# A change to a kernel

A Trainium2 kernel in Tile. Each change is traced through the code before it is run; then its result is given, and at the end why.

## The inputs

From the reference program:

~~~python
D_MODEL = 1024
BATCH = 1
SEQ = 1024
DEPTH = 2
N_MIXERS = 2
N_A_LAYERS = (DEPTH + 1) // 2
N_B_LAYERS = DEPTH // 2
RMS_EPS = 1e-6
LRU_WIDTH = D_MODEL
LRU_HEADS = 4
LRU_BLOCK = LRU_WIDTH // LRU_HEADS
CONV_WIDTH = 4
LRU_C = 8.0
RWKV_HEAD = 64
RWKV_HEADS = D_MODEL // RWKV_HEAD
DECAY_LORA = 64
AAA_LORA = 64
GATE_LORA = 128
RWKV_GN_EPS = 64e-5
MEM_LEN = 256
MEM_HEADS = 4
MEM_HEAD_DIM = D_MODEL // MEM_HEADS
D_FF = 4 * D_MODEL
kernel_name = "hybrid_rglru_rwkv7_memxattn"
~~~

The reference program's inputs, by name, type and shape:

~~~text
x: float32 [1, 1024, 1024]
mem: float32 [1, 256, 1024]
ln_gains: float32 [2, 6, 1024]
mem_norm: float32 [1024]
a_conv_w: float32 [1, 4, 1024]
a_conv_b: float32 [1, 1024]
a_w_in: float32 [1, 1024, 2048]
a_b_in: float32 [1, 2048]
a_gate_w: float32 [1, 2, 4, 256, 256]
a_gate_b: float32 [1, 2, 4, 256]
a_lambda: float32 [1, 1024]
a_w_out: float32 [1, 1024, 1024]
a_b_out: float32 [1, 1024]
b_mu: float32 [1, 6, 1024]
b_w_rkv: float32 [1, 3, 1024, 1024]
b_w0: float32 [1, 1024]
b_w1: float32 [1, 1024, 64]
b_w2: float32 [1, 64, 1024]
b_a0: float32 [1, 1024]
b_a1: float32 [1, 1024, 64]
b_a2: float32 [1, 64, 1024]
b_g1: float32 [1, 1024, 128]
b_g2: float32 [1, 128, 1024]
b_k_k: float32 [1, 1024]
b_k_a: float32 [1, 1024]
b_r_k: float32 [1, 16, 64]
b_gn_g: float32 [1, 1024]
b_gn_b: float32 [1, 1024]
b_w_o: float32 [1, 1024, 1024]
c_w_q: float32 [2, 1024, 1024]
c_w_kv: float32 [2, 1024, 2048]
c_w_o: float32 [2, 1024, 1024]
m_w_up: float32 [2, 1024, 4096]
m_w_down: float32 [2, 4096, 1024]
~~~

## The kernel

This version passes the check below. Parts that the changes do not touch are left out, as marked.

~~~python
from contextlib import ExitStack, contextmanager
import concourse.bass as bass
import concourse.tile as tile
from concourse import mybir
from concourse.masks import make_identity
F32 = mybir.dt.float32
F32R = mybir.dt.float32r
AF = mybir.ActivationFunctionType
ALU = mybir.AluOpType
AX = mybir.AxisListType
PSUM = bass.MemoryType.PSUM
DRAM = bass.MemoryType.DRAM
BUFS = {"u": 45}
LATE = 2
FETCH = (0, 2)
HALVES = 6
START = (1, 2, 2)
UP = (2, 2)
DOWN = (2, 2)
DSUMS = {"t1": ((0, 0), (0, 1), (0, 0)), "t2": ((0, 0), (1, 1), (0, 0)),
         "t3": ((0, 1), (1, 1), (0, 1)), "t4": ((1, 0), (1, 0), (0, 0))}
ROOM = {"w": 2}
D = 1024
KT = 8
EPS = 1e-6
class Nothing:
    def __getattr__(self, name):
        return self
    def __getitem__(self, key):
        return self
    def __call__(self, *a, **k):
        return self
    def __iter__(self):
        return iter([self, self])
class Net:
    def __init__(self, ctx, tc, I, plan=None):
        self.rec = plan is None
        self.plan = [] if self.rec else plan
        self.taken = self.loaded = self.split_done = 0
        self.raws, self.parts, self.rows = {}, {}, {}
        self.later, self.between = [], []
        self.depth, self.ahead = 2, 3
# ... lines 43 to 49 left out
        self.cpool = ctx.enter_context(tc.tile_pool(name="cp", bufs=1))
        self.up = ctx.enter_context(tc.tile_pool(name="up", bufs=1))
        self.zp = ctx.enter_context(tc.tile_pool(name="zp", bufs=1))
        self.sp = ctx.enter_context(tc.tile_pool(name="sp", bufs=24))
        self.pstack = None
        self.psum_layout(4, 0)
        self.dp = ctx.enter_context(tc.tile_pool(name="dp", bufs=1, space=DRAM))
# ... lines 57 to 67 left out
    def pin(self, ins):
        return self.tc.keep_in_program_order(ins)
    @contextmanager
    def behind(self):
        with ExitStack() as stack:
            if not self.rec:
                last = {i.engine: i for i in self.nc.cur_bb.bb.instructions}
                for i in last.values():
                    stack.enter_context(self.tc.issue_after(i))
            yield
    def nm(self, s):
        self.n += 1
        return f"{s}{self.n}"
    def const(self, shape, name):
        return self.cpool.tile(shape, F32, name=name, tag=name)
    def unit(self, dt=F32, tag="u"):
        return self.up.tile([128, 1024], dt, name=self.nm(tag), tag=tag, bufs=BUFS[tag])
    def half_big(self, shape, dt=F32):
        return self.zp.tile([128] + shape, dt, name=self.nm("z"), tag="z", bufs=2)
    def big(self, shape=(8, 512)):
        return [self.half_big(list(shape)) for _ in range(2)]
    def small(self, n=4):
        return self.sp.tile([128, 4], F32, name=self.nm("s"), tag="s")[:, :n]
    def psum_layout(self, two, one):
        if self.rec:
            self.pp = self.pq = Nothing()
            return
        if self.pstack is not None:
            self.pstack.close()
        self.pstack = self.ctx.enter_context(ExitStack())
        pool = lambda n, b: self.pstack.enter_context(self.tc.tile_pool(name=self.nm(n), bufs=b, space=PSUM))
        self.pp = pool("pp", two) if two else None
        self.pq = pool("pq", one) if one else None
    def psum(self):
        return self.pp.tile([128, 1024], F32, name=self.nm("p"), tag="p")
    def bank(self):
        return self.pq.tile([128, 512], F32, name=self.nm("q"), tag="q")
    def dram(self, shape, dt=F32):
        n = self.nm("d")
        return self.dp.tile(shape, dt, name=n, tag=n)
# ... lines 108 to 113 left out
        def add(name, ap, n):
            nonlocal pos
            rows.append((ap.rearrange("a (k p) -> (a k) p", p=128), pos, n * 8))
            self.coli[name] = pos
            pos += n * 8
# ... lines 119 to 134 left out
    def cols_fill(self, queue, upto):
        nc = self.nc
        t = self.unit()
        start = self.col_rows[0][1]
        o = 0
        while self.col_rows and self.col_rows[0][1] + self.col_rows[0][2] <= upto:
            ap, pos, n = self.col_rows.pop(0)
            queue.dma_start(t[o:o + n, 0:128], ap)
            o += n
        p = self.part()
        nc.tensor.transpose(p[:, :o], t[:o, 0:128], self.ident[:o, :o])
        nc.vector.tensor_copy(self.colt[:, start:start + o], p[:, :o])
    def col(self, name, k):
        i = self.coli[name] + k
        return self.colt[:, i:i + 1]
    def colv(self, name, n=8):
        i = self.coli[name]
        return self.colt[:, i:i + n]
    def bcast(self, row):
        t = self.unit()
        self.nc.sync.dma_start(t, row.partition_broadcast(128))
        return t
    def split(self, src, h=None, l=None, view=None, eng=None):
        h = self.unit(F32R) if h is None else h
        l = self.unit(F32R) if l is None else l
        hv, lv = (h, l) if view is None else (view(h), view(l))
        self.nc.scalar.copy(hv, src)
        (eng or self.nc.vector).tensor_tensor(lv, src, hv, ALU.subtract)
        return h, l
    def load(self, desc):
        kind, w = desc[0], desc[1]
        dma = self.nc.sync.dma_start
        if kind == "d":
            v = w.rearrange("(j e p) (n c) -> e n p j c", e=2, p=128, n=2)
            raw = {}
            for e, n in ((0, 0), (1, 0), (0, 1), (1, 1)):
                raw[e, n] = [self.unit() for _ in range(2)]
                for i, t in enumerate(raw[e, n]):
                    dma(t.rearrange("p (j c) -> p j c", j=2), v[e, n, :, 2 * i:2 * i + 2, :])
            return raw
        if kind == "a":
            two = [self.unit() for _ in range(2)]
            for i, t in enumerate(two):
                dma(t.rearrange("p (j c) -> p j c", j=2), self.spill[w][:, desc[2], 2 * i:2 * i + 2, :])
            return two
        if kind == "b":
            return None
        if kind == "w":
            two = [self.unit() for _ in range(2)]
            for i, t in enumerate(two):
                f = (2 * desc[2] + i) * 128
                dma(t.rearrange("p (k f) -> p k f", f=128), w[:, f:f + 128].rearrange("(k p) f -> p k f", p=128))
            return two
        raw = self.unit()
        if kind == "f":
            dma(raw.rearrange("p (k f) -> p k f", f=128), w.rearrange("(k p) f -> p k f", p=128))
        elif kind == "k":
            n = 128 // len(w)
            for i, r in enumerate(w):
                dma(raw[i * n:i * n + n], r)
        elif kind == "g":
            for g in range(2):
                dma(raw[:, g * 512:g * 512 + 512].rearrange("p (k j) -> p k j", k=2),
                    w[g].rearrange("(k p) j -> p k j", p=128))
        elif kind == "v":
            dma(raw.rearrange("p (k f) -> p k f", f=256), w.rearrange("(k p) f -> p k f", p=128))
        return raw
# ... lines 202 to 214 left out
    def within(self, i, j, room):
        return j < len(self.plan) and sum(ROOM.get(e[0], 1) for e in self.plan[i + 1:j + 1]) <= room
    def advance(self, i):
        while self.split_done < self.loaded and self.within(i, self.split_done, self.depth):
            j = self.split_done
            raw = self.raws.pop(j)
            kind = self.plan[j][0]
            if kind == "w":
                self.parts[j] = raw, self.split(raw[0])
            elif kind == "d":
                self.parts[j] = self.rows[self.plan[j][2]] = raw
            elif kind == "a":
                self.parts[j] = [self.split(t) for t in raw]
            elif kind == "b":
                self.parts[j] = self.combine_d(*self.plan[j][1:])
            else:
                self.parts[j] = self.split(raw)
            self.split_done += 1
    def part(self):
        return self.bank() if self.pq is not None else self.psum()[:, 0:512]
    def halves(self):
        if self.pq is not None:
            return [self.bank() for _ in range(2)]
        p = self.psum()
        return [p[:, 0:512], p[:, 512:1024]]
    def wf(self, w, f):
        return self.take(("f", w[:, f * 128:f * 128 + 128]))
    def wk(self, rows):
        return self.take(("k", rows if isinstance(rows, list) else [rows]))
    def mm3(self, o, a, b, first, last, **kw):
        ah, al = a
        bh, bl = b
        mm = self.nc.tensor.matmul
        mm(o, ah, bh, start=first, stop=False, **kw)
        mm(o, ah, bl, start=False, stop=False, **kw)
        mm(o, al, bh, start=False, stop=last, **kw)
    def rstd(self, src, junk, n=D, eps=EPS, ss=None):
        nc = self.nc
        if ss is None:
            ss = self.small(1)
            nc.scalar.activation(junk, src, AF.Square, accum_out=ss)
        v = self.small(1)
        nc.gpsimd.tensor_scalar(v, ss, 1.0 / n, eps, ALU.mult, ALU.add)
        r = self.small(1)
        nc.gpsimd.tensor_tensor(r, v, self.nhalf[:, :1], ALU.pow)
        return r
    def prenorm_tile(self, x):
        o = self.unit()
        r = self.rstd(x, o)
        self.nc.vector.tensor_scalar(o, x, r, None, ALU.mult)
        return o
    def half(self, n=512, tiles=None):
        m = 1024 // n
        c = KT // m
        tiles = [self.unit(F32R) for _ in range(2 * c)] if tiles is None else tiles
        h, l = tiles[:c], tiles[c:]
        at = lambda t, k: t[k // m][:, (k % m) * n:(k % m) * n + n]
        return [(at(h, k), at(l, k)) for k in range(KT)]
# ... lines 273 to 292 left out
    def combine_in(self, xs, hf, g, B):
        nc = self.nc
        raw = B.setdefault("raw", {})
        for k in range(KT):
# ... lines 297 to 303 left out
            nc.scalar.activation(t[:, o], p, AF.Copy, scale=self.colt[:, g + k:g + k + 1])
        def parts(name, ts, big=False):
            if big:
                z = self.half_big([4, 1024], F32R)
                st = [z[:, i, :] for i in range(4)]
            else:
                st = [self.unit(F32R) for _ in range(4)]
            for i, t in enumerate(ts):
                self.split(t, st[i], st[2 + i])
            at = lambda o, k: st[o + k // 2][:, (k % 2) * 512:(k % 2) * 512 + 512]
            B[name] = [(at(0, k), at(2, k)) for k in range(4)]
# ... lines 315 to 352 left out
    def combine_d(self, name, g):
        f = self.rows[g]
        if name in DSUMS:
            o, x, y = DSUMS[name]
            for i in range(2):
                self.nc.gpsimd.tensor_tensor(f[o][i], f[x][i], f[y][i], ALU.subtract)
            return [self.split(f[o][0]), self.split(f[o][1], eng=self.nc.gpsimd)]
        return [self.split(t) for t in f[{"b11": (0, 0), "b21": (1, 0), "b22": (1, 1)}[name]]]
    def product(self, o, a, b, first, last):
        h, l = a
        for k in range(4):
            ks = slice(k * 128, k * 128 + 128)
            self.mm3(o, (h[:, ks], l[:, ks]), b[k], first and k == 0, last and k == 3, skip_group_check=True)
    def cphase(self, w, n, B, func, evac, ahead=2):
        nc = self.nc
        a, b = slice(0, 512), slice(512, 1024)
        st = {}
        def begin(i):
            two, first = self.take(("w", w, i))
            h, l = first
            x, z = self.part(), self.part()
            c0, c1 = self.unit(), self.unit()
            self.product(x, (h[:, a], l[:, a]), B["b11"], True, False)
            nc.scalar.copy(c0[:, a], x)
            self.product(z, (h[:, b], l[:, b]), B["b21"], True, True)
            nc.vector.tensor_add(c0[:, a], c0[:, a], z)
            st[i] = x, c0, c1, two, first
        def finish(i):
            x, c0, c1, two, first = st[i]
            st[i] = x, [], c0, c1, self.combine_w(two, first)
        def p6(x, y, c0, c1, A):
            self.product(x, A["s2"], B["t2"], False, False)
            nc.scalar.copy(c0[:, b], x)
        def p5(x, y, c0, c1, A):
            y.append(self.part())
            self.product(y[0], A["s1"], B["t1"], True, False)
            nc.scalar.copy(c1[:, b], y[0])
        def p7(x, y, c0, c1, A):
            self.product(x, A["s3"], B["t3"], False, False)
            nc.vector.tensor_add(c1[:, b], c1[:, b], x)
        def p3(x, y, c0, c1, A):
            self.product(y[0], A["s4"], B["b22"], False, True)
            nc.vector.tensor_add(c0[:, b], c0[:, b], y[0])
        def p4(x, y, c0, c1, A):
            self.product(x, A["a22"], B["t4"], False, True)
            nc.scalar.activation(c1[:, a], x, func)
        def end(i):
            c0, c1 = st.pop(i)[2:4]
            nc.scalar.activation(c0, c0, func)
            nc.scalar.activation(c1[:, b], c1[:, b], func)
            behind.append(evac(i, c0, c1))
        behind = []
        def rest():
            while behind:
                behind.pop(0)()
        def together(two, mid=lambda: None):
            for i in two:
                if i == n - 1:
                    self.depth, self.ahead = 0, 0
                begin(i)
                finish(i)
            mid()
            for step in (p5, p6, p7, p3, p4):
                for i in two:
                    step(*st[i])
            for i in two:
                end(i)
        together(range(ahead), self.catch_up)
        for i in range(ahead, n - 2):
            begin(i)
            finish(i)
            rest()
            for step in (p6, p5, p7, p3, p4):
                step(*st[i])
            end(i)
        together(range(n - 2, n), rest)
        return rest
    def fphase(self, w, fs, x, evac, spread=False):
        for i in range(0, len(fs), 2):
            pair = fs[i:i + 2]
            ws = [self.wf(w, f) for f in pair]
            ps = [self.psum() for _ in pair]
            for hf in range(2):
                turns = [(k, j) for k in range(KT) for j in range(len(pair))]
                for k, j in turns if spread else sorted(turns, key=lambda t: t[1]):
                    (wh, wl), p = ws[j], ps[j]
                    ks = slice(k * 128, k * 128 + 128)
                    s = slice(hf * 512, hf * 512 + 512)
                    self.mm3(p[:, s], (wh[:, ks], wl[:, ks]), x[hf][k], k == 0, k == KT - 1)
                    if hf and self.between:
                        self.between.pop(0)()
                self.catch_up()
            for f, p in zip(pair, ps):
                evac(f, p)
    def tile_of(self, z):
        return lambda tt: z[tt // 4][:, :, (tt % 4) * 128:(tt % 4) * 128 + 128]
    def tphase(self, rows, z, post):
        zs = {}
        def zsplit(tt):
            if tt < 8:
                zs[tt] = self.split(z(tt), view=lambda t: t.rearrange("p (k t) -> p k t", t=128))
# ... lines 454 to 467 left out
    def catch_up(self):
        while self.later:
            self.later.pop(0)()
    def tail(self, grow, xsrc, xdst, nextg, raw=None, last=False, combine=False):
        nc = self.nc
        gb = self.bcast(grow)
        st = {"xs": []}
        xt = {} if combine else []
        mlp = last or raw is not None
        def turn(xs, hf):
            if combine:
                return self.combine_in(xs, hf, nextg, xt)
            xt.append(self.transpose_in(xs, nextg, None if raw is None else (lambda k: raw[hf][:, k, :])))
        todo, held = {}, {}
        def fetch(tt):
            if tt < 8 and tt not in held:
                held[tt] = self.unit()
                nc.sync.dma_start(held[tt], xsrc[tt * 128:tt * 128 + 128, :])
        def first(tt, src, ss):
# ... lines 487 to 491 left out
            def second():
# ... lines 493 to 506 left out
                def third():
                    nc.vector.tensor_scalar(o, x, rn, None, ALU.mult)
                    st["xs"].append(o)
                    if tt % 4 == 3:
                        self.later.append(lambda xs=st["xs"]: turn(xs, tt // 4))
                        st["xs"] = []
                todo[tt, 2] = third
            todo[tt, 1] = second
        def post(tt, src, ss=None):
            self.catch_up()
            first(tt, src, ss)
            for t, n in ((tt - 1, 1), (tt - 2, 2)) + (((tt, 1), (tt - 1, 2), (tt, 2)) if tt == 7 or mlp and tt == 3 else ()):
                if (t, n) in todo:
                    todo.pop((t, n))()
        return post, xt
    def head(self, x, g, raw=None, beside=(0, 0)):
        xt = []
        ts = [self.unit() for _ in range(8)]
        for i, t in enumerate(ts):
            self.nc.sync.dma_start(t, x[i * 128:i * 128 + 128, :])
        for hf in range(2):
            xs = [self.prenorm_tile(t) for t in ts[hf * 4:hf * 4 + 4]]
            self.memkv(0, beside[hf])
            xt.append(self.transpose_in(xs, g, None if raw is None else (lambda k: raw[hf][:, k, :])))
        return xt
    def lncol(self, layer, i):
        return self.coli["ln"] + (layer * 6 + i) * 8
    def rglru_cols(self):
# ... lines 535 to 547 left out
        nc.vector.tensor_scalar(self.gbh, self.colv("gate_b", 16), 0.5, None, ALU.mult)
    def rglru(self, xt, post):
        nc, I = self.nc, self.I
        self.rglru_cols()
# ... lines 552 to 555 left out
        def u_head(hd):
            def evac(f, p):
                k = f - 8
                u = self.unit()
                nc.scalar.activation(u, p, AF.Identity, bias=self.col("b_in", f))
                c = self.unit()
                cw = lambda tap: self.col("conv_w", tap * 8 + k)
                nc.vector.tensor_scalar(c, u, cw(3), self.col("conv_b", k), ALU.mult, ALU.add)
                for s in (1, 2, 3):
                    nc.vector.scalar_tensor_tensor(c[:, s:], u[:, :1024 - s], cw(3 - s), c[:, s:], ALU.mult, ALU.add)
                conv[k] = (c, *self.split(c))
            self.fphase(w_in, [8 + 2 * hd, 9 + 2 * hd], xt, evac)
        def g_head(hd):
            wh, wl = self.take(("g", I["a_gate_w"][0, :, hd]))
# ... lines 570 to 600 left out
        def y_tiles(fs):
            def evac(f, p):
                y = self.unit()
                nc.scalar.activation(y, p, AF.Gelu_apprx_tanh, bias=self.col("b_in", f))
                ys[f] = y
            self.fphase(w_in, fs, xt, evac)
        def mix(f):
            y, h = ys.pop(f), hs.pop(f)
            for hf in range(2):
                s = slice(hf * 512, hf * 512 + 512)
                nc.vector.tensor_mul(z[hf][:, f, :], y[:, s], h[:, s])
# ... lines 612 to 620 left out
        def post_b(tt, p):
            t = self.unit()
            nc.vector.tensor_add(t, p, bb)
            post(tt, t)
        w = I["a_w_out"][0]
        self.tphase([w[k * 128:k * 128 + 128, :] for k in range(KT)], self.tile_of(z), post_b)
    def memory(self):
        nc, I = self.nc, self.I
        ts = self.mem
        self.mtd = self.dram([4, 128, 1024])
        self.kvd = [self.dram([8, 128, 512]) for _ in range(2)]
        self.kv_done = [0, 0]
        self.kv_store = None
        tiles = [self.unit(F32R) for _ in range(4)]
        self.mt = self.half(256, tiles)
        self.transpose_in([self.prenorm_tile(t) for t in ts], self.coli["mem_norm"], dst=self.mt)
        self.mt_tiles = tiles
    def memory_out(self):
        for i, t in enumerate(self.mt_tiles):
            self.pin(self.nc.sync.dma_start(self.mtd[i], t.bitcast(F32)))
    def memory_again(self):
        tiles = [self.unit(F32R) for _ in range(4)]
        for i, t in enumerate(tiles):
            self.nc.gpsimd.dma_start(t, self.mtd[i])
        self.mt = self.half(256, tiles)
# ... lines 646 to 671 left out
    def kv_flush(self):
        if self.kv_store is not None:
            d, t = self.kv_store
            self.pin(self.nc.sync.dma_start(d, t[:, 0:512]))
            self.kv_store = None
    def kv_load(self, layer):
# ... lines 678 to 689 left out
        return kt, vt
    def xattn(self, layer, xt, post):
        nc, I = self.nc, self.I
        q = {}
        def evac(f, p):
            q[f] = self.split(p)
# ... lines 696 to 698 left out
        kt, vt = self.kv_load(layer)
        self.fphase(I["c_w_q"][layer], list(range(8)), xt, evac)
        kt, vt = [[self.split(t) for t in x] for x in (kt, vt)]
        z = self.big()
        def scores(hd, hf):
            p = self.psum()
            for i in range(4):
                tt = hf * 4 + i
                ts = slice(tt * 128, tt * 128 + 128)
                for j in range(2):
                    f = 2 * hd + j
                    ks = slice((f % 4) * 256, (f % 4) * 256 + 256)
                    qh, ql = q[f]
                    kh, kl = kt[f // 4]
                    self.mm3(p[:, i * 256:i * 256 + 256], (qh[:, ts], ql[:, ts]), (kh[:, ks], kl[:, ks]), j == 0, j == 1)
            mx = self.small(4)
            nc.vector.tensor_reduce(mx, p.rearrange("p (i m) -> p i m", m=256), op=ALU.max, axis=AX.X)
# ... lines 716 to 726 left out
        def flip(e):
            p = self.psum()
            for mt in range(2):
                for i in range(4):
                    nc.tensor.transpose(p[:, mt * 512 + i * 128:mt * 512 + i * 128 + 128],
                                        e[:, i * 256 + mt * 128:i * 256 + mt * 128 + 128], self.ident)
            return self.split(p)
        def values(hd, hf, pt):
            ph, pl = pt
            p = self.psum()
            for j in range(2):
                c = slice(hd * 256 + j * 128, hd * 256 + j * 128 + 128)
                for mt in range(2):
                    s = slice(mt * 512, mt * 512 + 512)
                    vh, vl = vt[mt]
                    self.mm3(p[:, j * 512:j * 512 + 512], (vh[:, c], vl[:, c]), (ph[:, s], pl[:, s]), mt == 0, mt == 1)
            nc.scalar.copy(z[hf][:, 2 * hd:2 * hd + 2, :], p.rearrange("p (j t) -> p j t", t=512))
# ... lines 744 to 754 left out
    def mlp(self, layer, xt, raw, post, late=None):
# ... lines 756 to 759 left out
        def out(i, c0, c1):
# ... lines 761 to 765 left out
            def sums():
                r11, r21 = [half(c0)[:, e] for e in range(2)]
                r12, r22 = [half(c1)[:, e] for e in range(2)]
                st = [self.unit() for _ in range(2)]
                s1, s2, s3, s4 = [half(t)[:, e] for t in st for e in range(2)]
                tt = nc.gpsimd.tensor_tensor
                tt(s1, r21, r22, ALU.add)
                tt(s2, s1, r11, ALU.subtract)
                nc.gpsimd.dma_start(to[:, 3:5], half(st[0]))
                tt(s3, r11, r21, ALU.subtract)
                tt(s4, r12, s2, ALU.subtract)
                nc.gpsimd.dma_start(to[:, 5:7], half(st[1]))
            return sums
        self.depth, self.ahead = UP
        self.psum_layout(0, 8)
        rest = self.cphase(up, 16, xt, AF.Relu, out)
        self.depth, self.ahead = DOWN
        acc = self.big((4, 1024))
        raw += [t.rearrange("p t (k c) -> p (t k) c", c=512) for t in acc]
# ... lines 785 to 792 left out
        W = lambda g: self.take(("d", down[g * 1024:g * 1024 + 1024, :], g))
        W(0)
        for g in range(4):
# ... lines 796 to 798 left out
            for n, (name, qa, qb, bank, begins, ends, to) in enumerate(steps):
                if n == 5 and g < 3:
                    W(g + 1)
                A = self.take(("a", g, qa))
                B = self.take(("b", qb, g))
# ... lines 804 to 808 left out
                        at = slice((j % 2) * 512 + p * 128, (j % 2) * 512 + p * 128 + 128)
                        bt = slice((j % 2) * 512, (j % 2) * 512 + 512)
                        self.mm3(o, [t[:, at] for t in A[j // 2]], [t[:, bt] for t in B[j // 2]],
                                 begins and j == 0, ends and j == 3, skip_group_check=True)
                    for e, s, new in to:
                        to_ = acc[e][:, p, s]
                        if new and g == 0:
                            nc.scalar.copy(to_, o)
                        else:
                            nc.vector.tensor_add(to_, to_, o)
                    if g == 3 and name == "p3":
                        post(p, acc[0][:, p, :])
                    if g == 3 and name == "p7" and layer == 1 and p == 3:
                        sq = [self.small(1) for _ in range(2)]
                        nc.scalar.activation(self.unit()[:, right], acc[1][:, 3, right], AF.Square, accum_out=sq[0])
                    if g == 3 and name == "p4":
                        if layer == 1 and p == 3:
                            nc.scalar.activation(self.unit()[:, left], acc[1][:, 3, left], AF.Square, accum_out=sq[1])
                            nc.gpsimd.tensor_tensor(sq[0], sq[0], sq[1], ALU.add)
                            post(7, acc[1][:, 3, :], sq[0])
                        else:
                            post(4 + p, acc[1][:, p, :])
                if g == 0 and n == 1:
                    rest()
TURNS = [[f] for f in range(6)] + [[6, 7]]
SL, SO, ST = (2, 5, 8, 9), (2, 5, 8, 9), (5, 8, 12, 13)
ML, ME, MS = range(9, 17), range(10, 18), range(11, 19)
SE = [lambda nc: nc.gpsimd] * 3 + [lambda nc: nc.vector]
MQ = lambda nc, f: nc.sync if f < 4 else nc.gpsimd
DA = (2, 1)
LD = 6
POST = lambda nc: nc.vector
LC = 0.5 * 0.6065306597126334
def rwkv_consts(self):
    nc = self.nc
    c = self.const
    self.omu = c([128, 48], "omu")
    nc.vector.tensor_scalar(self.omu, self.colv("mu", 48), -1.0, 1.0, ALU.mult, ALU.add)
    self.w0h = c([128, 8], "w0h")
    nc.vector.tensor_scalar(self.w0h, self.colv("w0"), 0.5, None, ALU.mult)
    self.a0h = c([128, 8], "a0h")
    nc.vector.tensor_scalar(self.a0h, self.colv("a0"), 0.5, None, ALU.mult)
    self.kah = c([128, 8], "kah")
    nc.vector.tensor_scalar(self.kah, self.colv("k_a"), 0.5, None, ALU.mult)
    self.kam = c([128, 8], "kam")
    nc.vector.tensor_scalar(self.kam, self.colv("k_a"), -1.0, 1.0, ALU.mult, ALU.add)
    self.nkk = c([128, 8], "nkk")
    nc.vector.tensor_scalar(self.nkk, self.colv("k_k"), -1.0, None, ALU.mult)
    self.ind = c([128, 2], "ind")
    nc.gpsimd.memset(self.ind, 0.0)
    nc.gpsimd.memset(self.ind[0:64, 0:1], 1.0)
    nc.gpsimd.memset(self.ind[64:128, 1:2], 1.0)
    self.id64 = c([128, 64], "id64")
    nc.vector.tensor_add(self.id64, self.ident[:, 0:64], self.ident[:, 64:128])
    self.mask1 = c([128, 128], "mask1")
    nc.gpsimd.memset(self.mask1, 1.0)
    self.mask2 = c([128, 64], "mask2")
    nc.gpsimd.memset(self.mask2, 1.0)
    for h in range(2):
        r = slice(h * 64, h * 64 + 64)
        nc.gpsimd.affine_select(self.mask1[r, 0:64], self.mask1[r, 0:64], pattern=[[1, 64]], base=0,
                                channel_multiplier=-1, compare_op=ALU.is_ge, fill=0.0)
        nc.gpsimd.affine_select(self.mask2[r, :], self.mask2[r, :], pattern=[[1, 64]], base=-1,
                                channel_multiplier=-1, compare_op=ALU.is_ge, fill=0.0)
    self.db = c([128, 256], "db")
    self.pc = c([128, 128], "pc")
    self.ones = c([128, 128], "ones")
    nc.gpsimd.memset(self.ones, 0.0)
    for h in range(2):
        nc.gpsimd.memset(self.ones[h * 64:h * 64 + 64, h * 64:h * 64 + 64], 1.0)
def rwkv_make_mix(self, X, i, hf, out, js=range(KT // 2)):
    nc = self.nc
    def parts(m):
        h, l = self.split(m)
        out.extend((h[:, s], l[:, s]) for s in (slice(0, 512), slice(512, 1024)))
# ... lines 884 to 897 left out
def rwkv_lora_weights(self, parts):
# ... lines 899 to 903 left out
    for w, mu, n in parts:
        cs = slice(o, o + n)
        nc.sync.dma_start(rv[:, :, cs], w.rearrange("(k p) c -> p k c", p=128))
        i = self.coli["mu"] + mu * 8
        for dst, m in ((now, self.omu[:, mu * 8:mu * 8 + 8]), (prev, self.colt[:, i:i + 8])):
            nc.vector.tensor_tensor(dst.rearrange("p (k c) -> p k c", c=128)[:, :, cs], rv[:, :, cs],
                                    m.unsqueeze(2).broadcast_to([128, 8, n]), ALU.mult)
        o += n
    return [self.split(t) for t in (prev, now)]
def rwkv_early(self):
    rwkv_consts(self)
    I = self.I
    return rwkv_lora_weights(self, [(I["b_w1"][0], 1, 64), (I["b_a1"][0], 4, 64)])
def rwkv_gate(self):
    return rwkv_lora_weights(self, [(self.I["b_g1"][0], 5, 128)])
def rwkv(self, X, xt, lw_wa, lw_g, post):
# ... lines 920 to 922 left out
    Vd = self.dram([1024, 2, 512])
    XTd = self.dram([128, 8, 1024])
    G1d, G2d = (self.dram([128, 8, 1024]) for _ in range(2))
    Pd = self.dram([1024, 1024])
# ... lines 927 to 938 left out
    for hf in range(2):
        o = hf * 512
        for lw, sh, hid in maps:
            ps = [self.bank() for _ in range(2)]
            for (wh, wl), p in zip(lw, ps):
                for k in range(KT):
                    ks = slice(k * 128, k * 128 + 128)
                    self.mm3(p, (wh[:, ks], wl[:, ks]), xt[hf][k], k == 0, k == KT - 1)
            nc.scalar.copy(sh[:, o:o + 512], ps[0])
            nc.vector.tensor_add(hid[:, o + 1:o + 512], ps[1][:, 1:], sh[:, o:o + 511])
# ... lines 949 to 962 left out
    stmp = [self.sp.tile([128, 256], F32, name=self.nm("w"), tag="w", bufs=2) for _ in range(2)]
# ... lines 964 to 969 left out
    def decay(f):
        cs = slice(f * 128, f * 128 + 128)
        c1 = lambda t: t[:, f:f + 1]
        lw, a = self.unit(), self.unit()
        for t, r, b in ((lw, slice(0, 64), self.w0h), (a, slice(64, 128), self.a0h)):
            for hf in range(2):
                s = slice(hf * 512, hf * 512 + 512)
                p = self.bank()
                self.mm3(p, (wa2[0][r, cs], wa2[1][r, cs]), (hwa[0][r, s], hwa[1][r, s]), True, True)
                nc.scalar.activation(t[:, s], p, AF.Tanh, bias=c1(b), scale=0.5)
        nc.vector.tensor_scalar(lw, lw, -LC, -LC, ALU.mult, ALU.add)
        nc.vector.tensor_scalar(a, a, 0.5, 0.5, ALU.mult, ALU.add)
        IP = self.unit()
        nc.vector.tensor_tensor_scan(IP, d01, lw, 0.0, ALU.mult, ALU.add)
        P = lw
        nc.scalar.activation(P, IP, AF.Exp)
        nc.scalar.activation(IP, IP, AF.Exp, scale=-1.0)
        nc.sync.dma_start(Pd[cs, :], P)
        nc.scalar.copy(self.pc.rearrange("p (c q) -> p c q", q=8)[:, :, f], P[:, 63::64])
        dk[f] = a, P, IP
    def prep_head(f, pk):
        a, P, IP = dk[f]
        at = self.unit()
        nc.scalar.activation(at, pk, AF.Copy, scale=self.nkk[:, f:f + 1])
        nc.vector.tensor_mul(IP, IP, pk)
        dk[f] = a, P, IP, at
# ... lines 996 to 1009 left out
    def prep(f, pk):
        prep_head(f, pk)
        if f < 6:
            prep_rest(f)
        if f == 7:
            rwkv_make_mix(self, X, 0, 0, xr[0], range(2, 4))
            gram(5)
            rwkv_make_mix(self, X, 0, 1, xr[1])
            prep_rest(6)
    def sums(f):
        ps = sm[f] = self.bank()
        for tt in range(8):
            self.between.append(lambda tt=tt: mm(ps[:, tt * 2:tt * 2 + 2], st_k[f][0][:, tt * 128:tt * 128 + 128], self.ind,
                                                 start=True, stop=True))
    def gram(f):
        sq, a, at = st_k.pop(f)
        ps = sm.pop(f)
        d2 = self.sp.tile([128, 16], F32, name=self.nm("d2"), tag="d2", bufs=3)
# ... lines 1028 to 1051 left out
    def solve_load(q):
        sol[q] = L, xt_ = [self.unit() for _ in range(2)]
        (nc.sync if q == 3 else nc.gpsimd).dma_start(L, Ld[q].rearrange("b q h c s t -> (b q h c) (s t)"))
        SE[q](nc).memset(xt_, 0.0)
        SE[q](nc).memset(xt_[:, ::33], 1.0)
    def solve(q):
# ... lines 1058 to 1062 left out
        def one(s):
            n, m = s + 1, 31 - s
            tv = tmp[:, :n * m].rearrange("p (j t) -> p j t", t=m)
            with (self.behind() if q == 3 else ExitStack()):
                eng.tensor_tensor(tv, xv_[:, 0:n, s:s + 1].broadcast_to([128, n, m]),
                                  Lv[:, s:s + 1, s + 1:].broadcast_to([128, n, m]), ALU.mult)
                eng.tensor_tensor(xv_[:, 0:n, s + 1:], xv_[:, 0:n, s + 1:], tv, ALU.add)
# ... lines 1070 to 1074 left out
    def solve_store(q):
        L, xt_ = sol.pop(q)
        nc.scalar.copy(L[0:64].rearrange("p (s j) -> p s j", j=32), xt_[0:64].rearrange("p (j s) -> p s j", s=32))
        nc.sync.dma_start(Xd[q].rearrange("b q h c s t -> (b q h c) (s t)"), xt_)
        nc.sync.dma_start(Xnd[2 * q:2 * q + 2].rearrange("q h c s t -> (q h c) (s t)"), L[0:64])
    def merge_load(f):
        dma = MQ(nc, f).dma_start
        XT = self.unit()
        (nc.vector if f < 4 else nc.gpsimd).memset(XT, 0.0)
        XN = self.unit()
# ... lines 1085 to 1092 left out
    def merge(f):
        XN, XT = mg.pop(f)
# ... lines 1095 to 1113 left out
    def merge_store(f):
        MQ(nc, f).dma_start(XTd[:, f, :], xts.pop(f))
    def aside(step):
        for fn, steps in ((solve_load, SL), (solve, SO), (solve_store, ST), (merge, ME), (merge_load, ML), (merge_store, MS)):
            for i, at in enumerate(steps):
                if at == step:
                    with (self.behind() if fn != solve else ExitStack()):
                        fn(i)
    self.depth, self.ahead = DA
    decay(0)
    for i, fs in enumerate(TURNS):
# ... lines 1125 to 1134 left out
    def early(f):
        ld[f] = self.unit()
        nc.sync.dma_start(ld[f], Pd[f * 128:f * 128 + 128, :])
    def evac_r(f, p):
        r = ld.pop(f)
        nc.vector.tensor_mul(r, r, p)
        nc.sync.dma_start(MVd[:, f, 1, :], r)
    for i, fs in enumerate([[0, 1], [2], [3], [4], [5], [6, 7]]):
        for f in fs:
            early(f)
        if i == 5:
            self.later.append(lambda: rwkv_make_mix(self, X, 3, 0, xv[0], range(3)))
        if i in (1, 2):
            sums(5 + i)
        self.fphase(I["b_w_rkv"][0, 0], fs, xr, evac_r, spread=i == 0)
        if i == 0:
            prep_rest(7)
        if i in (1, 2):
            gram(5 + i)
        aside(len(TURNS) + i)
    rwkv_make_mix(self, X, 3, 0, xv[0], range(3, 4))
    rwkv_make_mix(self, X, 3, 1, xv[1])
    lowr = self.half_big([4, 1024], F32R)
    raw = self.unit()
    nc.sync.dma_start(raw, hgd)
    hg = self.split(raw, lowr[:, 0, :], lowr[:, 1, :])
    raw = self.unit()
    nc.sync.dma_start(raw, I["b_g2"][0])
    g2 = self.split(raw, lowr[:, 2, :], lowr[:, 3, :])
    vk = []
    def evac_v(f, p):
        cs = slice(f * 128, f * 128 + 128)
        vt = self.unit()
        nc.scalar.copy(vt, p)
        pr, kp = ld.pop(f)
        nc.vector.scalar_tensor_tensor(pr, pr, self.col("r_k", f), kp, ALU.mult, ALU.mult)
        if f % 2 == 0:
            vk[:] = [self.unit() for _ in range(2)]
        for e in range(2):
            pt = self.bank()
            for i in range(4):
                tt = e * 4 + i
                nc.tensor.transpose(pt[:, i * 128:i * 128 + 128], vt[:, tt * 128:tt * 128 + 128], self.ident)
            nc.scalar.copy(vk[e].rearrange("p (t h g i) -> p t h g i", h=2, g=2, i=64)[:, :, :, f % 2, :],
                           pt.rearrange("p (t h i) -> p t h i", h=2, i=64))
            if f % 2:
                for h in range(2):
                    nc.sync.dma_start(Vd[e * 512:e * 512 + 512, h, (f - 1) * 64:(f + 1) * 64].rearrange("(t p) i -> p t i", p=128),
                                      vk[e].rearrange("p (t h i) -> p t h i", h=2, i=128)[:, :, h, :])
        g1 = self.unit()
        for e in range(2):
            s = slice(e * 512, e * 512 + 512)
            bp = self.bank()
            mm(bp, self.ones, pr[:, s], start=True, stop=True)
            nc.vector.tensor_mul(vt[:, s], vt[:, s], bp)
            gp = self.bank()
            self.mm3(gp, (g2[0][:, cs], g2[1][:, cs]), (hg[0][:, s], hg[1][:, s]), True, True)
            nc.scalar.activation(g1[:, s], gp, AF.Copy, scale=self.col("gn_g", f))
            nc.vector.scalar_tensor_tensor(vt[:, s], vt[:, s], self.col("gn_b", f), gp, ALU.add, ALU.mult)
        for src, dst in ((g1, G1d), (vt, G2d)):
            for h in range(2):
                nc.sync.dma_start(dst[(f % 2) * 64:(f % 2) * 64 + 64, (f // 2) * 2 + h, :], src[h * 64:h * 64 + 64, :])
    def early(f):
        cs = slice(f * 128, f * 128 + 128)
        ld[f] = [self.unit() for _ in range(2)]
        nc.sync.dma_start(ld[f][0], MVd[:, f, 1, :])
        for h in range(2):
            nc.sync.dma_start(ld[f][1][hr[h], :], STd[hr[h], f, 1 - h, :])
    svv = lambda t: t.rearrange("p (h q i) -> p q h i", q=8, h=2)
    heads = [(q, h) for q in range(4) for h in range(2)]
    cst, prs, z, mvb = {}, {}, [], []
    def load(n):
        if n >= 8:
            return
        ts = slice(n * 128, n * 128 + 128)
        if n < 2:
            mv = self.half_big([8, 2, 2, 128])
            for h in range(2):
                nc.gpsimd.memset(mv[hr[1 - h], :, h, :, :], 0.0)
            mvb.append(mv)
        mv = mvb[n % 2]
        sts = []
        for g in range(2):
            st = self.unit().rearrange("p (e q w t) -> p e q w t", e=2, q=4, w=2)
            for e in range(2):
                es = slice(n * 128 + e * 64, n * 128 + e * 64 + 64)
                nc.sync.dma_start(st[:, e], STd[:, 4 * g:4 * g + 4, :, es])
            sts.append(st)
        for h in range(2):
            for w in range(2):
                nc.sync.dma_start(mv[hr[h], :, h, w, :], MVd[hr[h], :, w, ts])
        xu = self.unit().rearrange("p (q t) -> p q t", t=128)
        nc.sync.dma_start(xu, XTd[:, :, ts])
        pcs = self.unit().rearrange("p (e q t) -> p e q t", e=2, q=8)
        for e in range(2):
            c, cs = 2 * n + e, slice(e * 64, e * 64 + 64)
            cst[c] = dict(st=[t[:, e] for t in sts], mv=mv[:, :, :, :, cs], xt=xu[:, :, cs],
                          pcs=pcs[:, e], pcc=self.pc[:, c * 8:c * 8 + 8].unsqueeze(2), gts=[])
    def load_late(n):
        if n >= 8:
            return
        ts = slice(n * 128, n * 128 + 128)
        svs = []
        for e in range(2):
            sv = self.unit()
            for h in range(2):
                nc.sync.dma_start(sv[hr[1 - h], h * 512:h * 512 + 512], Vd[n * 128 + e * 64:n * 128 + e * 64 + 64, h, :])
            svs.append(svv(sv))
        gs = [self.unit().rearrange("p (k t) -> p k t", t=128) for _ in range(2)]
        for t, d in zip(gs, (G1d, G2d)):
            nc.sync.dma_start(t, d[:, :, ts])
        for e in range(2):
            cst[2 * n + e].update(sv=svs[e], gs=gs)
    def scan_scale(c):
        if c >= 15:
            return
        s = cst[c]
        s["sc"] = self.unit()
        scv = s["sc"].rearrange("p (q w t) -> p q w t", q=8, w=2)
        for g in range(2):
            qs = slice(4 * g, 4 * g + 4)
            nc.gpsimd.tensor_tensor(scv[:, qs], s["st"][g], s["pcc"][:, qs].unsqueeze(3).broadcast_to([128, 4, 2, 64]), ALU.mult)
    def scan_gram(c, groups):
        if c >= 16:
            return
        s = cst[c]
        for g in groups:
            gt = self.unit()[:, 0:768].rearrange("p (q h w) -> p q h w", q=2, h=2)
            pv = self.bank().rearrange("p (q h w) -> p q h w", q=2, h=2)
            for pp in range(2):
                q = 2 * g + pp
                for h in range(2):
                    mm(pv[:, pp, h, :], s["st"][q // 4][:, q % 4].rearrange("p w t -> p (w t)"), s["mv"][:, q, h], start=True, stop=True)
            for h in range(2):
                o = hr[1 - h]
                nc.vector.tensor_tensor(gt[o, :, h, 0:64], pv[o, :, h, 0:64],
                                        self.mask2[o].unsqueeze(1).broadcast_to([64, 2, 64]), ALU.mult)
                nc.scalar.copy(gt[hr[h], :, h, 0:64], s["mv"][hr[h], 2 * g:2 * g + 2, h, 0, :])
            nc.vector.tensor_tensor(gt[:, :, :, 64:128], pv[:, :, :, 64:128],
                                    self.mask1[:, 0:64].unsqueeze(1).unsqueeze(1).broadcast_to([128, 2, 2, 64]), ALU.mult)
            if c < 15:
                if g % 2 == 0:
                    s["tp"] = self.bank().rearrange("p (q h i) -> p q h i", q=4, h=2)
                tp = s["tp"][:, 2 * (g % 2):2 * (g % 2) + 2]
                for pp in range(2):
                    q = 2 * g + pp
                    nc.tensor.transpose(tp[:, pp].rearrange("p h i -> p (h i)"), s["sc"][:, q * 128:q * 128 + 128], self.ident)
                nc.scalar.copy(gt[:, :, :, 128:192], tp)
            s["gts"].append(gt)
    yq = lambda t: t.rearrange("p (q i) -> p q i", i=64)
    over = lambda t: t.unsqueeze(2).broadcast_to([128, 8, 64])
    def post_mean(c):
        s = cst[c]
        s["n"] = mean, var = [self.sp.tile([128, 8], F32, name=self.nm("g8"), tag="g8", bufs=8) for _ in range(2)]
        nc.vector.tensor_reduce(mean, yq(s["y"][:, 0:512]), op=ALU.add, axis=AX.X)
        nc.gpsimd.tensor_scalar(mean, mean, -1.0 / 64, 0.0, ALU.mult, ALU.add)
    def post_var(c):
        s = cst[c]
        y = s["y"]
        mean, var = s["n"]
        nc.vector.tensor_tensor(yq(y[:, 0:512]), yq(y[:, 0:512]), over(mean), ALU.add)
        self.pin(nc.scalar.activation(y[:, 512:1024], y[:, 0:512], AF.Square))
        nc.vector.tensor_reduce(var, yq(y[:, 512:1024]), op=ALU.add, axis=AX.X)
        nc.gpsimd.tensor_scalar(var, var, 1.0 / 64, 64e-5, ALU.mult, ALU.add)
        nc.gpsimd.tensor_tensor(var, var, self.nhalf[:, :8], ALU.pow)
    def post_norm(c):
        s = cst[c]
        y = s["y"]
        mean, var = s["n"]
        POST(nc).tensor_tensor(yq(y[:, 0:512]), yq(y[:, 0:512]), over(var), ALU.mult)
    def flip_out(c):
        s = cst.pop(c)
        y, (g1, g2) = s["y"], s["gs"]
        p = self.part()
        for q in range(4):
            nc.tensor.transpose(p[:, q * 128:q * 128 + 128], y[:, q * 128:q * 128 + 128], self.ident)
        if c % 2 == 0:
            z.append(self.unit().rearrange("p (k t) -> p k t", t=128))
        t = slice((c % 2) * 64, (c % 2) * 64 + 64)
        o = z[-1][:, :, t]
        nc.vector.tensor_mul(o, p.rearrange("p (k t) -> p k t", t=64), g1[:, :, t])
        nc.gpsimd.tensor_add(o, o, g2[:, :, t])
    turns = [[0, 1]] + [[f] for f in range(2, 8)]
    for f in turns[0]:
        early(f)
    for i, fs in enumerate(turns):
        for f in turns[i + 1] if i < 6 else []:
            early(f)
        self.fphase(I["b_w_rkv"][0, 2], fs, xv, evac_v, spread=i == 0)
        aside(len(TURNS) + 6 + i)
        if fs[-1] == LD:
            load(0)
    scan_scale(0)
    scan_gram(0, range(4))
    load_late(0)
    self.depth, self.ahead = 2, 3
    self.psum_layout(0, 8)
    for h in range(2):
        nc.gpsimd.memset(cst[0]["sv"][hr[h], :, h, :], 0.0)
    for c in range(16):
        if c % 2 == 0:
            with (ExitStack() if c else self.behind()):
                load(c // 2 + 1)
                load_late(c // 2 + 1)
        s = cst[c]
        sv, gts, mv, pcc, xtc, pcs = s["sv"], s["gts"], s["mv"], s["pcc"], s["xt"], s["pcs"]
        dbv = self.db[:, 0:128].rearrange("p (q a t) -> p q a t", a=2, t=8)[:, :, c % 2, c // 2:c // 2 + 1]
        gt_of = lambda q: gts[q // 2][:, q % 2]
        W, U, S, wsb = [], [], [], []
        y = self.unit()
        yp = self.bank()
        Y = yp.rearrange("p (q i) -> p q i", i=64)
        for m in range(2):
            ph = self.bank()
            reg = [ph[:, x * 256:x * 256 + 256].rearrange("p (q i) -> p q i", i=64) for x in range(2)]
            W.append(reg[0]); U.append(reg[1]); S.append(reg[0])
            for q, h in heads:
                mm(W[m][hr[h], q, :], gt_of(m * 4 + q)[:, h, 0:64], sv[:, m * 4 + q, h, :], start=True, stop=True)
            w_ = y[:, 512 + m * 256:768 + m * 256].rearrange("p (q i) -> p q i", i=64)
            nc.scalar.copy(w_, W[m])
            wsb.append(w_)
            for q, h in heads:
                mm(Y[hr[h], m * 4 + q, :], mv[:, m * 4 + q, h, 1, :], sv[:, m * 4 + q, h, :],
                   start=(m == 0 and q == 0), stop=False)
            if c < 15:
                for h in range(2):
                    nc.gpsimd.tensor_tensor(pcs[hr[h], m * 4:m * 4 + 4, :], sv[hr[h], m * 4:m * 4 + 4, h, :],
                                            pcc[hr[h], m * 4:m * 4 + 4].broadcast_to([64, 4, 64]), ALU.mult)
        scan_scale(c + 1)
        scan_gram(c + 1, (0, 1))
        if c > 1:
            flip_out(c - 2)
        if c:
            post_var(c - 1)
# ... lines 1369 to 1375 left out
        if c < 15:
            for m in range(2):
# ... lines 1378 to 1380 left out
                for h in range(2):
                    nc.vector.tensor_add(cst[c + 1]["sv"][hr[h], qs, h, :], pcs[hr[h], qs, :], S[m][hr[h]])
        scan_gram(c + 1, (3,))
        if c:
# ... lines 1385 to 1402 left out
def network(net, I, out):
# ... lines 1404 to 1408 left out
    net.cols_fill(net.nc.gpsimd, 256)
    xt = net.head(x[0], net.lncol(0, 0), beside=START[1:])
    net.memory_out()
    net.memkv(0, 8 - sum(START))
    net.cols_fill(net.nc.gpsimd, 328)
    post, nxt = net.tail(g(0, 1), x[0], x[1], net.lncol(0, 2))
    net.rglru(xt, post)
    for l in range(2):
        if l == 1:
            xt = nxt
            post, nxt = net.tail(g(1, 1), x[3], x[4], net.lncol(1, 2))
            rwkv(net, raw, xt, *early, post)
        post, xt = net.tail(g(l, 3), x[3 * l + 1], x[3 * l + 2], net.lncol(l, 4), combine=True)
        net.xattn(l, nxt, post)
        raw = []
        if l == 0:
            post, nxt = net.tail(g(0, 5), x[2], x[3], net.lncol(1, 0), raw=raw)
        else:
            post, nxt = net.tail(g(1, 5), x[5], x[6], None, last=True)
        net.mlp(l, xt, raw, post, [lambda: early.append(rwkv_early(net)), lambda: early.append(rwkv_gate(net))] if l == 0 else None)
def kernel(**inputs):
    import numpy as np
# ... lines 1431 to 1434 left out
    for name in inputs:
        a = np.ascontiguousarray(inputs[name])
        arrays["in_" + name] = a
        I[name] = nc.dram_tensor("in_" + name, a.shape, mybir.dt.from_np(a.dtype), kind="ExternalInput").ap()
    out = nc.dram_tensor("out", (1, 1024, 1024), F32, kind="ExternalOutput").ap()
    dry = Net(None, None, I)
    network(dry, I, out)
    with tile.TileContext(nc, schedule_with_timeline_sim=True) as tc:
        with ExitStack() as ctx:
            network(Net(ctx, tc, I, dry.plan), I, out)
    r = run_bass_kernel_spmd(nc, [arrays], core_ids=[0])
    return r.results[0]["out"]
~~~

## The check

Each version is built for the chip and then run in the instruction-level simulator with its race detector on. The run must end, and the outputs must be finite and agree with the reference within bounds. A version can fail by a data race, a semaphore race, a deadlock, NaN or inf, wrong values, a read of memory that it has not written, or a refusal by the build. The simulator fills memory that was never written with NaN and refuses most reads of bytes that still belong to an earlier tile. Tile gives a tile its slot at its first write; tiles of one tag take their slots in the order in which the code first writes them, while other ready work may be reordered; a deadlock over slots is found when the kernel is built.

## Change 1, to the kernel above

~~~diff
--- before.py
+++ after.py
@@ -836,7 +836,7 @@
 SE = [lambda nc: nc.gpsimd] * 3 + [lambda nc: nc.vector]
 MQ = lambda nc, f: nc.sync if f < 4 else nc.gpsimd
 DA = (2, 1)
-LD = 6
+LD = 3
 POST = lambda nc: nc.vector
 LC = 0.5 * 0.6065306597126334
 def rwkv_consts(self):
@@ -1166,6 +1166,10 @@
         cs = slice(f * 128, f * 128 + 128)
         vt = self.unit()
         nc.scalar.copy(vt, p)
+        if f == 1:
+            self.depth, self.ahead = DA
+            with self.behind():
+                self.advance(self.taken - 1)
         pr, kp = ld.pop(f)
         nc.vector.scalar_tensor_tensor(pr, pr, self.col("r_k", f), kp, ALU.mult, ALU.mult)
         if f % 2 == 0:
@@ -1223,13 +1227,18 @@
         for h in range(2):
             for w in range(2):
                 nc.sync.dma_start(mv[hr[h], :, h, w, :], MVd[hr[h], :, w, ts])
-        xu = self.unit().rearrange("p (q t) -> p q t", t=128)
-        nc.sync.dma_start(xu, XTd[:, :, ts])
         pcs = self.unit().rearrange("p (e q t) -> p e q t", e=2, q=8)
         for e in range(2):
             c, cs = 2 * n + e, slice(e * 64, e * 64 + 64)
-            cst[c] = dict(st=[t[:, e] for t in sts], mv=mv[:, :, :, :, cs], xt=xu[:, :, cs],
+            cst[c] = dict(st=[t[:, e] for t in sts], mv=mv[:, :, :, :, cs],
                           pcs=pcs[:, e], pcc=self.pc[:, c * 8:c * 8 + 8].unsqueeze(2), gts=[])
+    def load_solved(n):
+        if n >= 8:
+            return
+        xu = self.unit().rearrange("p (q t) -> p q t", t=128)
+        nc.sync.dma_start(xu, XTd[:, :, n * 128:n * 128 + 128])
+        for e in range(2):
+            cst[2 * n + e].update(xt=xu[:, :, e * 64:e * 64 + 64])
     def load_late(n):
         if n >= 8:
             return
@@ -1317,16 +1326,19 @@
     turns = [[0, 1]] + [[f] for f in range(2, 8)]
     for f in turns[0]:
         early(f)
+    self.depth, self.ahead = 0, sum(DA)
     for i, fs in enumerate(turns):
         for f in turns[i + 1] if i < 6 else []:
             early(f)
         self.fphase(I["b_w_rkv"][0, 2], fs, xv, evac_v, spread=i == 0)
         aside(len(TURNS) + 6 + i)
         if fs[-1] == LD:
-            load(0)
+            with self.behind():
+                load(0)
     scan_scale(0)
     scan_gram(0, range(4))
     load_late(0)
+    load_solved(0)
     self.depth, self.ahead = 2, 3
     self.psum_layout(0, 8)
     for h in range(2):
@@ -1335,6 +1347,7 @@
         if c % 2 == 0:
             with (ExitStack() if c else self.behind()):
                 load(c // 2 + 1)
+                load_solved(c // 2 + 1)
                 load_late(c // 2 + 1)
         s = cst[c]
         sv, gts, mv, pcc, xtc, pcs = s["sv"], s["gts"], s["mv"], s["pcc"], s["xt"], s["pcs"]
~~~

### Trace

**Step 1. The hunks in order.**
- `LD = 6` becomes `LD = 3`. The early `load(0)` moves to the v turn ending in f=3. It touches tags `u` and `z`, plus DRAM `STd` and `MVd`.
- `evac_v` at f==1 sets `depth, ahead` to `DA` and calls `advance(self.taken - 1)` inside `behind()`. It touches weight split tiles of tag `u`, on scalar and vector.
- `load` loses `xu`. A new `load_solved(n)` loads it from `XTd` and adds key `xt` to two `cst` entries.
- Before the v loop, `depth, ahead = 0, sum(DA)`, that is 0 and 3.
- The early `load(0)` goes inside `behind()`, and `load_solved(0)` follows `load_late(0)`.
- In the chunk loop, `load_solved(c // 2 + 1)` is placed between `load` and `load_late`.

No matmul, PSUM pool or operand shape is altered.

**Step 2. When does `load(0)` now run, and is its data already written?** `TURNS` has 7 entries, so the first phase is steps 0 to 6, the r phase `aside(len(TURNS) + i)` is 7 to 12, and the v phase is 13 to 19. The v turns are [0,1],[2],[3],[4],[5],[6],[7]. The old place is i=5, after `aside(18)`; the new one is i=2, after `aside(15)`.

`load(0)` reads `STd[:, 4*g:4*g+4, :, es]` and `MVd[hr[h], :, w, ts]`, for all eight f. `MVd` with w=1 is written by `evac_r`, over all of 0..7, before the v loop. The writers of `MVd` w=0 and of `STd` are in left-out lines, apparently in `prep_rest`. The last such call is `prep_rest(7)`, at r turn 0, step 7. The v-phase `early(f)` already reads `STd` with no relation to the merge steps. The printed lines show no later writer of either array. On what is printed, the move is behind all writers.

**Step 3. Does the split of `xu` from `load` matter?** `XTd[:, f, :]` is written by `merge_store(f)` at steps `MS = range(11, 19)`. f=4 is stored at step 15, and f=5, 6, 7 at 16, 17, 18. Had `xu` stayed in `load(0)` at step 15, it would have read three planes not yet written in program order. The new `load_solved(0)` stands after the v loop, hence after `aside(19)`. All eight stores precede it in code, and Tile's access tracking makes the DMA wait on their completion. The suspected premature read is closed by that placement.

**Step 4. Is key `xt` present at every use?** The loop reads `s["xt"]` at the top of each c.
- c=0: `load_solved(0)` gave `cst[0]` and `cst[1]` their `xt`. At c=0, `load(1)` creates `cst[2]` and `cst[3]`, and `load_solved(1)` updates them before c=2.
- c=6: `load(4)` creates 8 and 9, which are updated at once.
- c=12: n=7 creates 14 and 15.
- c=14: n=8 returns from all three functions.

`scan_scale(0)` and `scan_gram(0, ...)` run before `load_solved(0)`, and use `st`, `pcc`, `mv`, `sc`, `gts` and `tp` only. `update` does not discard other keys, and `flip_out` pops an entry only two chunks later. The slices match the old ones: ts is n*128 to n*128+128, with e*64 within it.

**Step 5. The `z` slots.** The tag has two. In rwkv, X is the previous mlp's `acc`, both of them. Its last reads are in `rwkv_make_mix(self, X, 3, 1, xv[1])`, before `lowr` is allocated. `lowr` then takes one slot, until `evac_v(7)` has used `hg` and `g2`. `mv` for n=0 takes the second, at step 15 rather than 18. No printed line asks for a `z` tile between those steps. `mv` for n=1 comes at c=0, after `lowr`'s last reader. Size: 8*2*2*128 = 4096 floats, equal to `lowr`. The memsets cover `hr[1-h]` and the DMAs `hr[h]`, so both partition halves of each h are filled.

**Step 6. The lookahead.** With `DA` = (2,1), the last r take could already have split v0 and v1. `take` itself is left out; the test it relies on is `within`. Under depth 0, `within(i, i, 0)` sums an empty slice, so the current weight is still split. Nothing further is.

At f==1 both v0 and v1 have been taken. If `taken` counts takes, `taken - 1` is v1's index, and `advance` with depth 2 splits v2 (sum 1) and v3 (sum 2). Both are raw already, because 0+3 covers v2 to v4 from v1. The loop stops at `self.split_done < self.loaded` in any case, so `raws.pop(j)` cannot meet an unloaded entry. Even an off-by-one would only alter how far ahead splitting goes.

In the dry run no raw should be loaded, so `advance(-1)` would find 0 < 0 and do nothing; `behind` skips itself under `rec`. The plan's order is unchanged, since no `take` moved.

**Step 7. Can the `u` slots deadlock?** There are 45. At turn 0 the weights are 2*2 split plus 3 raws = 7, where formerly 4+4+1 = 9; pressure falls there. After f=1 it returns to the old rule.

From step 15 two `st` tiles are added; `pcs` has no write until c=0 and so no slot. At i=3: `xv` 4 tiles of h and l per half, 16 in all; current weight 2, two splits 4, a raw 1; `ld` 4; `vt`, `g1`, `vk` 4; the tail's `gb` 1; the merge pipeline about 5 to 7 (its body is partly unseen); `st` 2. That is about 39 to 41. At i=6 the new set has one tile fewer than before, since `xu` comes later. The total is not exact, but it stays below 45.

**Step 8. Does `behind()` add a cycle?** It adds edges from newly traced instructions to the last earlier instruction of the same engine. For `advance` these are scalar copies behind `nc.scalar.copy(vt, p)` and vector subtractions behind an earlier vector op. For `load(0)` they are sync DMAs and gpsimd memsets behind earlier ones. All edges point backwards in code order, as slot order does. A cycle would need an earlier instruction that waits for a later one, for instance for its slot, and nothing printed shows such a cycle.

**Step 9. Slot order after the loop.** `xu` for n=0 is now first written after `sc`, `gts`, `sv` and `gs`. The set live at c=0 is the same as before. The later `memset(cst[0]["sv"][hr[h], :, h, :], 0.0)` touches `sv` only, whose other half comes from `load_late(0)`, and is unaffected. New operands are plain DMA from DRAM into SBUF on the sync queue, which the Trainium skill's DMA page names for simple loads.

**Step 10. Weighing.** No certain fault was found. The riskiest new access is the early `load(0)` read of `STd` and `MVd`, closed by `prep_rest(7)` and `evac_r` preceding the v loop. The read of `XTd` is closed by `load_solved(0)` standing after `merge_store(7)`. The remaining doubt is slot pressure at i=3 to 5 with the merge body unseen. The forecast is a pass.

Verdict before the run: it passes the check (chance of passing: 84 in 100).

### Result

The version passed the check.

## Why change 1 passed

A near version produced NaN or inf:

~~~text
NonfiniteError: d1590_10000 has 49152 nan elements, 37.5%
~~~

From that version to this one:

~~~diff
--- before.py
+++ after.py
@@ -1228,11 +1228,16 @@
             for w in range(2):
                 nc.sync.dma_start(mv[hr[h], :, h, w, :], MVd[hr[h], :, w, ts])
-        xu = self.unit().rearrange("p (q t) -> p q t", t=128)
-        nc.sync.dma_start(xu, XTd[:, :, ts])
         pcs = self.unit().rearrange("p (e q t) -> p e q t", e=2, q=8)
         for e in range(2):
             c, cs = 2 * n + e, slice(e * 64, e * 64 + 64)
-            cst[c] = dict(st=[t[:, e] for t in sts], mv=mv[:, :, :, :, cs], xt=xu[:, :, cs],
+            cst[c] = dict(st=[t[:, e] for t in sts], mv=mv[:, :, :, :, cs],
                           pcs=pcs[:, e], pcc=self.pc[:, c * 8:c * 8 + 8].unsqueeze(2), gts=[])
+    def load_solved(n):
+        if n >= 8:
+            return
+        xu = self.unit().rearrange("p (q t) -> p q t", t=128)
+        nc.sync.dma_start(xu, XTd[:, :, n * 128:n * 128 + 128])
+        for e in range(2):
+            cst[2 * n + e].update(xt=xu[:, :, e * 64:e * 64 + 64])
     def load_late(n):
         if n >= 8:
@@ -1334,4 +1339,5 @@
     scan_gram(0, range(4))
     load_late(0)
+    load_solved(0)
     self.depth, self.ahead = 2, 3
     self.psum_layout(0, 8)
@@ -1342,4 +1348,5 @@
             with (ExitStack() if c else self.behind()):
                 load(c // 2 + 1)
+                load_solved(c // 2 + 1)
                 load_late(c // 2 + 1)
         s = cst[c]
~~~

The weak place is the earlier `load(0)`. With `LD = 3` it follows the v turn `[3]`, at i = 2, after `aside(len(TURNS) + 6 + i)`, which is `aside(15)`. `MS = range(11, 19)` puts `merge_store(f)` at step 11 + f, so only planes f = 0 to 4 of `XTd` have been stored there.

The near version kept `nc.sync.dma_start(xu, XTd[:, :, ts])` inside `load`. Planes 5, 6 and 7 were then read before their writes in code order, and Tile's tracking of accesses does not make a read wait for a write traced after it. For n = 0 the slice has 128 × 8 × 128 = 131072 elements. Three planes are 3 × 128 × 128 = 49152, or 37.5%, the message's exact count. The tensor `d1590_10000` is thus very likely `XTd`, although the message does not name it so.

Here `load_solved(0)` stands after the v loop, behind `aside(19)` and all eight stores, the last being at step 18. Tile then makes that DMA wait for them. The deciding rule comes from the code's step tables and from Tile's tracking of accesses in program order. In the passing kernel `LD = 6` protected the same read: `load(0)` followed `aside(18)`, where plane 7 had just been stored.

On a chip. No chip run of this version is shown, and a pass in the simulator leaves that open.

The trace in hindsight. The forecast was right. Step 3 decided it: "f=4 is stored at step 15, and f=5, 6, 7 at 16, 17, 18" is the near version's failure exactly, and its three missing planes give the 37.5%. 

Step 2 rested on left-out writers of `STd` and of `MVd` with w = 0; step 6 guessed at `take`, including the dry-run `advance(-1)`; step 7 guessed the merge pipeline's tiles, so its 39 to 41 of 45 is an estimate. The pass settles, for this version, that the build finds no deadlock over slots and that the early reads of `STd` and `MVd` meet written data in the simulator.

To carry over. When a load is moved earlier in a stepped pipeline, list each DRAM tensor it reads and compare the new step with the step of the last store to every slice; a read that fails this can be split off and left behind that store, as here.
